# A change to a kernel

A Trainium2 kernel in raw Bass. Each change is traced through the code before it is run; then its result is given, and at the end why.

## The inputs

From the reference program:

~~~python
D_MODEL = 1024
BATCH = 1
SEQ = 2048
DEPTH = 1
DEC_BATCH = 8
DEC_SEQ = 16
PAST_LEN = 256
CHUNK = 64
LEFT_CHUNKS = 8
LEFT_CONTEXT = LEFT_CHUNKS * CHUNK
MIX_WIDTH = D_MODEL
HEAD_DIM = 64
ATT_WIDTH = MIX_WIDTH // 2
RWKV_WIDTH = MIX_WIDTH - ATT_WIDTH
ATT_HEADS = ATT_WIDTH // HEAD_DIM
RWKV_HEADS = RWKV_WIDTH // HEAD_DIM
MAX_REL_DIST = 128
DECAY_LORA = 64
ICLR_LORA = 64
RMS_EPS = 1e-6
GN_EPS = 64e-5
ATT_COLS = 4 * ATT_WIDTH
RWKV_SHIFT_COLS = 3 * RWKV_WIDTH + DECAY_LORA + ICLR_LORA
IN_COLS = ATT_COLS + RWKV_SHIFT_COLS + RWKV_WIDTH
kernel_name = 'hymba_chunkattn_rwkv7_stream_step'
F32 = jnp.float32
_drawn_inputs = setup_inputs
def setup_inputs(seed: int = 0) -> dict:
    key = jax.random.key(seed)
    ks = jax.random.split(key, 24)
    n = lambda i, shape: jax.random.normal(ks[i], shape, F32)
    win = min(LEFT_CONTEXT, PAST_LEN)
    return {
        'x_prompt': n(0, (BATCH, SEQ, D_MODEL)),
        'x_sample': n(1, (DEC_BATCH, DEC_SEQ, D_MODEL)),
        'cache_attn_k': n(2, (DEPTH, DEC_BATCH, ATT_HEADS, win, HEAD_DIM)),
        'cache_attn_v': n(3, (DEPTH, DEC_BATCH, ATT_HEADS, win, HEAD_DIM)),
        'state_rwkv_wkv': 0.1 * n(4, (DEPTH, DEC_BATCH, RWKV_HEADS, HEAD_DIM, HEAD_DIM)),
        'state_rwkv_shift': n(5, (DEPTH, DEC_BATCH, 1, RWKV_SHIFT_COLS)),
        'norm_gain': 1.0 + 0.05 * n(6, (DEPTH, D_MODEL)),
        'w_in': n(7, (DEPTH, D_MODEL, IN_COLS)) * D_MODEL ** -0.5,
        'q_norm_gain': 1.0 + 0.05 * n(8, (DEPTH, HEAD_DIM)),
        'k_norm_gain': 1.0 + 0.05 * n(9, (DEPTH, HEAD_DIM)),
        'rel_pos_bias': 0.1 * n(10, (DEPTH, ATT_HEADS, 2 * MAX_REL_DIST + 1)),
        'shift_mix': jax.random.uniform(ks[11], (DEPTH, RWKV_SHIFT_COLS), F32),
        'decay_base': jax.random.uniform(ks[12], (DEPTH, RWKV_WIDTH), F32, -6.0, -1.0),
        'decay_lora_up': 0.1 * n(13, (DEPTH, DECAY_LORA, RWKV_WIDTH)),
        'iclr_base': 0.1 * n(14, (DEPTH, RWKV_WIDTH)),
        'iclr_lora_up': n(15, (DEPTH, ICLR_LORA, RWKV_WIDTH)) * ICLR_LORA ** -0.5,
        'key_remove_scale': 0.85 + 0.05 * n(16, (DEPTH, RWKV_WIDTH)),
        'key_iclr_scale': 1.0 + 0.05 * n(17, (DEPTH, RWKV_WIDTH)),
        'bonus_scale': 0.1 * n(18, (DEPTH, RWKV_HEADS, HEAD_DIM)),
        'out_norm_gain': 1.0 + 0.05 * n(19, (DEPTH, RWKV_WIDTH)),
        'out_norm_bias': 0.01 * n(20, (DEPTH, RWKV_WIDTH)),
        'w_out': n(21, (DEPTH, MIX_WIDTH, D_MODEL)) * MIX_WIDTH ** -0.5,
    }
def setup_inputs(seed=0):
    import zlib
    import numpy as np
    out = dict(_drawn_inputs(seed))
    spreads = {}
    factors = {'q_norm_gain': 8.0, 'rel_pos_bias': 8.0, 'out_norm_gain': 3.085, 'out_norm_bias': 23.124}
    for name, (base, spread) in spreads.items():
        noise = np.random.default_rng([zlib.crc32(name.encode()), seed]).standard_normal(out[name].shape)
        drawn = base * np.exp(spread * noise) if base else spread * noise
        out[name] = __import__('jax').numpy.asarray(drawn.astype(out[name].dtype))
    for name, factor in factors.items():
        out[name] = (out[name] * factor).astype(out[name].dtype)
    return out
~~~

## The kernel

This version passes the check below. Parts that the changes do not touch are left out, as marked.

~~~python
import math
from contextlib import ExitStack
import concourse.bass as bass
from concourse import mybir
F32 = mybir.dt.float32
F32R = mybir.dt.float32r
ACT = mybir.ActivationFunctionType
ALU = mybir.AluOpType
AX_X = mybir.AxisListType.X
P = 128
D = 1024
KT = D // P
HD = 64
H = 8
PAIRS = H // 2
AW = H * HD
TILES = 16
DEC = TILES
NS, SL = 8, 16
PAST = 256
SLOTS = 5
WIN = SLOTS * P
NEAR = 2 * P
FAR = WIN - NEAR
MAXREL = 128
CH = 64
MASKED = -3.0e38
SCALE = HD ** -0.5
# ... lines 29 to 31 left out
def wait(eng, sem, value):
    if isinstance(value, int) and value <= 0:
        return
    eng.wait_ge(sem, value)
# ... lines 36 to 39 left out
def clear_semaphores(nc, held):
    with nc.Block() as block:
        @block.gpsimd
        def _(pool):
            numbers = sorted(sem.num for sem in held)
            first = numbers[0]
            for now, after in zip(numbers, numbers[1:] + [None]):
                if after != now + 1:
                    pool.sem_clear(range(first, now + 1))
                    first = after
SHARED_W = 37376
AT_X, AT_W, AT_XT, AT_RAW, AT_TEMP = 0, 16384, 24576, 28672, 30720
# ... lines 52 to 56 left out
XS_BLOCKS, V_BLOCKS = (0, 1, 2, 3, 4, 5, 6, 7, 12), (8, 9, 10, 11)
# ... lines 58 to 62 left out
        at = 5 if g == 0 else 0
# ... lines 64 to 71 left out
class Shared:
    def __init__(self, nc, ctx):
        self.nc = nc
        self.base = (nc.sbuf_base + 31) // 32 * 32
        ctx.enter_context(nc.sbuf_tensor("slab", [P, SHARED_W], F32))
        def sem(name):
            return ctx.enter_context(nc.semaphore("n_" + name))
# ... lines 79 to 89 left out
        self.k_stored, self.v_stored, self.new_stored, self.att_stored = (sem(n + "_stored") for n in ("k", "v", "new", "att"))
# ... lines 91 to 98 left out
        self.consts, self.params = self.place("consts", [P, CONST_W], AT_CONSTS), self.place("params", [P, PARAMS_W], AT_PARAMS)
# ... lines 100 to 104 left out
    def place(self, name, shape, word, dt=F32):
        assert word + math.prod(shape[1:]) <= SHARED_W
        return self.nc.alloc_sbuf_tensor_at(name, shape, dt, offset=self.base + 4 * word)
RING = SLOTS + 1
GAIN_AT, QK_GAIN_AT, FAR_AT, K_GAIN_AT, ATT_CONST_W = 0, KT, KT + 2, KT + 2 + H, KT + 2 + H + HD
def attention_phase(nc, io, shared):
    with ExitStack() as ctx:
        def sb(name, shape, dt=F32):
            return ctx.enter_context(nc.sbuf_tensor("a_" + name, shape, dt))
        held = []
        def sem(name):
            held.append(ctx.enter_context(nc.semaphore("a_" + name)))
            return held[-1]
        def bank(name, n=1):
            return ctx.enter_context(nc.psum_tensor("a_ps_" + name, [P, n * 512], F32))
# ... lines 120 to 125 stand in the diff
        w_hi, w_lo = (at(n, [P, KT, QKV], AT_X + i * KT * QKV, F32R) for i, n in enumerate(("w_hi", "w_lo")))
        x_tok = at("x", [P, D], AT_XT)
        xT = [at(f"xT{i}", [P, KT, P], word) for i, word in enumerate((AT_RAW, AT_RAW + D, AT_XT + D))]
        x_hi, x_lo = ([sb(f"x_{n}0", [P, KT, P], F32R), at(f"x_{n}1", [P, KT, P], AT_XT + (2 + i) * D, F32R)]
                      for i, n in enumerate(("hi", "lo")))
        stage = at("stage", [P, 3 * QKV], AT_TEMP)
        probs = [stage[:, i * PAIR_W:(i + 1) * PAIR_W].rearrange("p (e w) -> p e w", e=2) for i in range(2)]
        pT = stage[:, 2 * PAIR_W:3 * PAIR_W].rearrange("p (e j n) -> p e j n", e=2, j=SLOTS)
# ... lines 134 to 149 stand in the diff
        neg_max = [small[:, 4 + 2 * i:6 + 2 * i] for i in range(2)]
        row_sum = [small[:, 8 + 8 * i:16 + 8 * i] for i in range(2)]
# ... lines 152 to 160 stand in the diff
        w_hi_ready, w_lo_ready = sem("w_hi_ready"), sem("w_lo_ready")
        x_loaded, xT_loaded = sem("x_loaded"), [sem(f"xT_loaded{i}") for i in range(3)]
        x_sumsq, x_logms, x_rstd = sem("x_sumsq"), sem("x_logms"), sem("x_rstd")
        rstd_stored, row_loaded, x_by_row, x_normed, xT_stored = sem("rstd_stored"), sem("row_loaded"), sem("x_by_row"), sem("x_normed"), sem("xT_stored")
        x_hi_ready, x_lo_ready = sem("x_hi_ready"), sem("x_lo_ready")
# ... lines 166 to 174 stand in the diff
        k_stored, v_stored, new_stored = shared.k_stored, shared.v_stored, shared.new_stored
        xp, xs = rows_of(io["x_prompt"], D), rows_of(io["x_sample"], D)
# ... lines 177 to 179 left out
            return xs if n == DEC else xp[n * P:(n + 1) * P, :]
        def first_slot(t):
# ... lines 182 to 187 stand in the diff
                wait(sp, x_sumsq, n)
                sp.dma_start(x_tok[:], x_rows(n)).then_inc(x_loaded, 16)
# ... lines 190 to 195 left out
            def load_row(n):
                sp.wait_ge(rstd_stored, 16 * (n + 1))
                wait(sp, x_by_row, n)
                sp.dma_start(row[:], io["rstd"][n].rearrange("(o p) -> o p", o=1).broadcast_to([P, P])).then_inc(row_loaded, 16)
            def load_w(k):
                wait(sp, w_lo_ready, k - RAWS + 1)
                sp.dma_start(w_raw[k % RAWS], io["w_in"][0, k * P:(k + 1) * P, 0:QKV]).then_inc(w_loaded[k % RAWS], 16)
# ... lines 203 to 205 left out
            def store_kv(t):
                rows = slice((t - 12) * P, (t - 11) * P)
                sp.wait_ge(k_kept, t - 11)
                sp.dma_start(io["k_prompt_new"][0, 0, :, rows, :].rearrange("h s d -> s h d"),
                             k_out[:].rearrange("p (h d) -> p h d", h=H)).then_inc(k_stored, 16)
                sp.wait_ge(proj_read, 3 * (t + 1))
                sp.dma_start(io["v_prompt_new"][0, 0, :, rows, :].rearrange("h s d -> s h d"),
                             v[:, t % RING, :].rearrange("p (h d) -> p h d", h=H)).then_inc(v_stored, 16)
# ... lines 214 to 216 left out
            def load_for_projection():
                sp.wait_ge(xT_stored, 16 * (TILES + 1))
                sp.dma_start(shared.raw[0][:].rearrange("p k n -> p (k n)"), io["w_shift"][0]).then_inc(shared.shift_w_loaded[0], 16)
                sp.wait_ge(x_sumsq, DEC + 1)
                sp.wait_ge(proj_ready, 3 * TILES)
# ... lines 222 to 225 left out
            sp.dma_start(consts[:], io["att_consts"]).then_inc(consts_loaded, 16)
# ... lines 227 to 232 left out
            load_x(0)
            for k in range(5, KT):
# ... lines 235 to 243 stand in the diff
            load_x(2)
            for n in range(2):
                store_xT(n)
                load_xT(n + 3)
            for t in range(TILES):
# ... lines 249 to 260 left out
                if t + 5 <= DEC:
                    load_xT(t + 5)
# ... lines 263 to 271 stand in the diff
            store_o(TILES - 1)
        @block.gpsimd
        def _(pool):
            nc.gpsimd.memset(ident[:], 0.0).then_inc(ident_zero, 1)
# ... lines 276 to 282 stand in the diff
                nc.gpsimd.tensor_tensor(x_lo[n % 2][:], xT[n % 3][:], x_hi[n % 2][:].bitcast(F32), ALU.subtract).then_inc(x_lo_ready, 1)
            def norm_x(n):
                pool.wait_ge(row_loaded, 16 * (n + 1))
                pool.wait_ge(x_lo_ready, n + 1)
                by_token = row[:].rearrange("p (o n) -> p o n", o=1).broadcast_to([P, KT, P])
                nc.gpsimd.tensor_tensor(xT[n % 3][:], xT[n % 3][:], by_token, ALU.mult).then_inc(x_by_row, 1)
                pool.wait_ge(x_by_row, n + 1)
                gain = gainT.rearrange("p (k o) -> p k o", o=1).broadcast_to([P, KT, P])
                nc.gpsimd.tensor_tensor(xT[n % 3][:], xT[n % 3][:], gain, ALU.mult).then_inc(x_normed, 1)
            def keep_k(n):
                pool.wait_ge(qk_scaled, 2 * n + 2)
                wait(pool, k_stored, 16 * (n - 12))
                gain = k_gain.rearrange("p (o d) -> p o d", o=1).broadcast_to([P, H, HD])
# ... lines 296 to 311 stand in the diff
            norm_x(1)
            for t in range(TILES):
# ... lines 314 to 322 left out
        def _(act):
            act.preload_act_table_set(ACT_TABLES)
            def norm_stats(n):
# ... lines 326 to 331 left out
                nc.scalar.activation(logms, sumsq, ACT.Ln, scale=1.0 / D, bias=eps).then_inc(x_logms, 1)
                act.wait_ge(x_logms, n + 1)
                nc.scalar.activation(rstd[:, n:n + 1], logms, ACT.Exp, scale=-0.5).then_inc(x_rstd, 1)
            def split_hi(n):
                act.wait_ge(xT_loaded[n % 3], 16 * (n // 3 + 1))
                wait(act, proj_ready, 3 * (n - 1))
                nc.scalar.activation(x_hi[n % 2][:], xT[n % 3][:], ACT.Copy).then_inc(x_hi_ready, 1)
            def split_w(k):
                act.wait_ge(w_loaded[k % RAWS], 16 * (k // RAWS + 1))
                nc.scalar.activation(w_hi[:, k, :], w_raw[k % RAWS], ACT.Copy, scale=gainT[:, k:k + 1]).then_inc(w_hi_ready, 1)
            def product(n, g):
                return ps_s[:, g * 512:(g + 1) * 512] if n == 0 else ps_proj[:]
            def read_qk(n, g):
                act.wait_ge(proj_ready, 3 * n + g + 1)
                wait(act, qk_turned, 2 * (n - 1) + g + 1)
# ... lines 347 to 349 left out
                nc.scalar.activation(qk[:, g, :], product(n, g), ACT.Copy, scale=rstd[:, n:n + 1]).then_inc(proj_read, 1)
            def read_v(n):
                act.wait_ge(proj_ready, 3 * n + 3)
                wait(act, pv_done, NP * (n - 1))
                act.wait_ge(x_rstd, n + 1)
                nc.scalar.activation(v[:, n % RING, :], product(n, 2), ACT.Copy, scale=rstd[:, n:n + 1]).then_inc(proj_read, 1)
# ... lines 356 to 361 stand in the diff
                wait(act, qk_scaled, 2 * n + g - 1)
                nc.scalar.activation(qk_rstd[:, g * H:(g + 1) * H], qk_ss[:, g * H:(g + 1) * H], ACT.Ln, scale=1.0 / HD, bias=eps).then_inc(qk_logms, 1)
                act.wait_ge(qk_logms, 2 * n + g + 1)
                nc.scalar.activation(qk_rstd[:, g * H:(g + 1) * H], qk_rstd[:, g * H:(g + 1) * H], ACT.Exp, scale=-0.5).then_inc(qk_rstd_ready, 1)
# ... lines 366 to 378 stand in the diff
                if c == 0:
                    wait(act, inv_ready, t - 1)
                for e in range(2):
                    nc.scalar.activation(probs[s % 2][:, e, lo * P:WIN], probs[s % 2][:, e, lo * P:WIN], ACT.Exp,
                                         bias=neg_max[s % 2][:, e:e + 1],
                                         accum_out=row_sum[t % 2][:, 2 * c + e:2 * c + e + 1]).then_inc(p_ready, 1)
            def read_pT(t, c):
                s, lo = NP * t + c, first_slot(t)
                act.wait_ge(p_turned, s + 1)
                wait(act, pv_done, s)
                if lo < SLOTS - 1:
                    nc.scalar.activation(pT[:, :, lo:SLOTS - 1, :].rearrange("p e j n -> p e (j n)"),
                                         ps_p[:].rearrange("p (e n) -> p e n", e=2)[:, :, lo * P:OLD], ACT.Copy)
                nc.scalar.activation(pT[:, :, SLOTS - 1, :], ps_newest, ACT.Copy).then_inc(pT_ready, 1)
            def read_oT(t):
                act.wait_ge(pv_done, NP * (t + 1))
                wait(act, o_turned, t)
                nc.scalar.activation(oT[:], ps_out[:].rearrange("p (c n) -> p c n", c=NP), ACT.Copy).then_inc(oT_ready, 1)
            def split_shift_w():
                act.wait_ge(shared.shift_w_loaded[0], 16)
                act.wait_ge(proj_ready, 3 * (DEC + 1))
                nc.scalar.activation(shared.shift_w_first[0][:, 0], shared.raw[0][:], ACT.Copy).then_inc(shared.shift_w_hi, 1)
            def split_shift_x(k):
                act.wait_ge(shared.shift_x_loaded, 16)
                nc.scalar.activation(shared.shift_x_first[0][:, k], shared.shift_x[:, :, k, :], ACT.Copy).then_inc(shared.shift_x_hi, 1)
# ... lines 404 to 461 left out
        def _(dve):
            def split_lo():
                dve.wait_ge(x_hi_ready, 1)
                nc.vector.tensor_tensor(x_lo[0][:], xT[0][:], x_hi[0][:].bitcast(F32), ALU.subtract).then_inc(x_lo_ready, 1)
            def split_w(k):
                dve.wait_ge(w_hi_ready, k + 1)
                nc.vector.scalar_tensor_tensor(out=w_lo[:, k, :], in0=w_raw[k % RAWS], scalar=gainT[:, k:k + 1], in1=w_hi[:, k, :].bitcast(F32),
                                               op0=ALU.mult, op1=ALU.subtract).then_inc(w_lo_ready, 1)
            def sum_qk(n, g):
                dve.wait_ge(qk_sq, 2 * n + g + 1)
                wait(dve, qk_rstd_ready, 2 * n + g - 1)
                nc.vector.tensor_reduce(qk_ss[:, g * H:(g + 1) * H], qk_sq_out[:].rearrange("p (h d) -> p h d", h=H), AX_X,
                                        ALU.add).then_inc(qk_summed, 1)
            def scale_qk(n, g):
                dve.wait_ge(qk_rstd_ready, 2 * n + g + 1)
# ... lines 477 to 495 stand in the diff
                wait(dve, out_ready, t)
                nc.vector.reciprocal(row_inv, row_sum[t % 2]).then_inc(inv_ready, 1)
            def normalise(t):
# ... lines 499 to 501 left out
                inv = row_inv.rearrange("p (h o) -> p h o", o=1).broadcast_to([P, H, HD])
                nc.vector.tensor_tensor(o_tok[:], ps_turn[:].rearrange("p (h d) -> p h d", h=H), inv,
                                        ALU.mult).then_inc(out_ready, 1)
            def split_shift_w():
                dve.wait_ge(shared.shift_w_hi, 1)
                nc.vector.tensor_tensor(shared.shift_w_first[1][:, 0], shared.raw[0][:], shared.shift_w_first[0][:, 0].bitcast(F32),
                                        ALU.subtract).then_inc(shared.shift_w_lo, 1)
            def split_shift_x(k):
                dve.wait_ge(shared.shift_x_hi, k + 1)
                nc.vector.tensor_tensor(shared.shift_x_first[1][:, k], shared.shift_x[:, :, k, :], shared.shift_x_first[0][:, k].bitcast(F32),
                                        ALU.subtract).then_inc(shared.shift_x_lo, 1)
# ... lines 513 to 515 left out
            for k in range(KT):
                split_w(k)
# ... lines 518 to 523 stand in the diff
                if t > 1:
                    normalise(t - 2)
# ... lines 526 to 528 left out
                sum_qk(t + 1, 0)
                scale_qk(t + 1, 0)
# ... lines 531 to 537 stand in the diff
            for k in range(4):
                split_shift_x(k)
            normalise(TILES - 1)
        @block.tensor
        def _(pe):
            def first_projection():
                pe.wait_ge(x_hi_ready, 1)
                pe.wait_ge(x_lo_ready, 1)
                for k in range(KT):
                    pe.wait_ge(w_lo_ready, k + 1)
                    for g in range(3):
                        for i, (a, w) in enumerate(((x_hi, w_hi), (x_hi, w_lo), (x_lo, w_hi))):
                            mm = nc.tensor.matmul(ps_s[:, g * 512:(g + 1) * 512], a[0][:, k, :], w[:, k, g * AW:(g + 1) * AW],
# ... lines 551 to 553 left out
            def projection(n):
                for g in range(3):
                    for k in range(KT):
                        for i, (a, w) in enumerate(((x_hi, w_hi), (x_hi, w_lo), (x_lo, w_hi))):
# ... lines 558 to 563 left out
                            mm = nc.tensor.matmul(ps_proj[:], a[n % 2][:, k, :], w[:, k, g * AW:(g + 1) * AW],
                                                  start=(k == 0 and i == 0), stop=(k == KT - 1 and i == 2))
                            if k == KT - 1 and i == 2:
                                mm.then_inc(proj_ready, 1)
# ... lines 568 to 574 stand in the diff
                    last = nc.tensor.transpose(ps_turn[:, c * P:(c + 1) * P], qk[:, g, c * P:(c + 1) * P], ident[:])
                last.then_inc(qk_turned, 1)
# ... lines 577 to 600 stand in the diff
                wait(pe, pT_ready, s)
                for e in range(2):
# ... lines 603 to 609 stand in the diff
            def weigh_values(t, c):
                lo = first_slot(t)
                pe.wait_ge(pT_ready, NP * t + c + 1)
# ... lines 613 to 615 left out
                for j in range(lo, SLOTS):
                    for e in range(2):
                        h = 2 * c + e
                        mm = nc.tensor.matmul(ps_out[e * HD:(e + 1) * HD, c * P:(c + 1) * P],
                                              v[:, ring(t, j), h * HD:(h + 1) * HD], pT[:, e, j, :],
                                              start=(j == lo), stop=(j == SLOTS - 1))
# ... lines 622 to 628 stand in the diff
                last.then_inc(o_turned, 1)
            pe.wait_ge(ident_ready, 1)
            first_projection()
            ahead = projection(1)
            def fill(n):
                for _ in range(n):
                    next(ahead, None)
# ... lines 636 to 638 left out
            for t in range(TILES):
# ... lines 640 to 698 left out
def rwkv_projection_phase(nc, io, shared):
    with ExitStack() as ctx:
        def sb(name, shape, dt=F32):
            return ctx.enter_context(nc.sbuf_tensor("j_" + name, shape, dt))
        held = []
        def sem(name):
            held.append(ctx.enter_context(nc.semaphore("j_" + name)))
            return held[-1]
        def at(name, shape, word, dt=F32):
            return shared.place("j_" + name, shape, word, dt)
        W_PARTS = ((0, SHIFT_W0, AT_W), (4, 7, AT_TEMP), (7, SHIFT_TILES, None))
        def weights(n, i):
# ... lines 711 to 716 left out
            first = V_BLOCKS[0] - W_PARTS[2][0]
# ... lines 718 to 723 left out
        w_raw, xT = shared.raw, shared.shift_x
# ... lines 725 to 744 left out
        def first(g):
# ... lines 746 to 769 left out
        def kept(eng):
            eng.wait_ge(shared.k_stored, 16 * 4)
            eng.wait_ge(shared.v_stored, 16 * 4)
            eng.wait_ge(shared.new_stored, 16 * 4)
        @block.sync
        def _(sp):
            def load_w(b):
                sp.dma_start(w_raw[b % 2][:].rearrange("p k n -> p (k n)"), io["w_shift"][W_ORDER[b]]).then_inc(w_loaded[b % 2], 16)
            def load_x(g):
                n = tiles_of(g)
                sp.dma_start(xT[:, 0:n].rearrange("p a k n -> p a (k n)"),
                             io["xT"][first(g):first(g) + n].rearrange("a p k n -> p a (k n)")).then_inc(x_loaded, 16)
            def load_gate_w(i):
                wait(sp, shared.gate_w_lo, i)
                sp.dma_start(w_raw[0][:].rearrange("p k n -> p (k n)"), io["w_gate"][i]).then_inc(shared.gate_w_loaded[i % 2], 16)
# ... lines 785 to 809 left out
            for b in range(2, SHIFT_TILES):
                sp.wait_ge(w_lo_ready, b - 1)
                if b == 6:
                    sp.wait_ge(shared.att_stored, 16 * TILES)
# ... lines 814 to 817 left out
            sp.dma_start(v_share[:], io["shift_v"][0:1, :].broadcast_to([P, AW])).then_inc(mix_loaded, 16)
            for g in range(GROUPS + 1):
                for q, m, c, a, j, i in units(g):
# ... lines 821 to 834 left out
                    if g == GROUPS and c == 4:
# ... lines 836 to 841 left out
                        sp.dma_start(w_raw[1][:].rearrange("p k n -> p (k n)"), io["w_gate"][5]).then_inc(shared.gate_w_loaded[1], 16)
                        sp.wait_ge(v_raw_stored, 16 * (DEC + 1))
                        sp.dma_start(io["shift_v_new"][0:1, :], io["v_raw"][TILES * P:TILES * P + 1, :]).then_inc(last_stored, 16)
# ... lines 845 to 849 left out
                if g < GROUPS:
# ... lines 851 to 853 left out
                    if g == 1:
                        load_gate_w(0)
                        sp.dma_start(w_raw[1][:], io["xT"][0]).then_inc(shared.gate_x_loaded[0], 16)
# ... lines 857 to 861 left out
        def _(pool):
# ... lines 863 to 865 left out
            nc.gpsimd.tensor_scalar(rest[:], shift_in[:, :, 0], -1.0, 1.0, ALU.mult, ALU.add).then_inc(rest_ready, 1)
            pool.wait_ge(mix_loaded, 32)
            for q, (g, c, a) in enumerate(SHIFT_UNITS):
# ... lines 869 to 873 left out
                nc.gpsimd.tensor_tensor(v_prev[:], v_prev[:], v_raw[t % 2], ALU.subtract).then_inc(v_less, 1)
# ... lines 875 to 878 left out
                nc.gpsimd.tensor_tensor(v_raw[t % 2], v_prev[:], v_raw[t % 2], ALU.add).then_inc(v_mixed, 1)
        @block.scalar
        def _(act):
            def split_w(b):
                act.wait_ge(w_loaded[b % 2], 16 * (b // 2 + 1))
                nc.scalar.activation(w_hi[W_ORDER[b]], w_raw[b % 2][:], ACT.Copy).then_inc(w_hi_ready, 1)
            def split_x(g, k):
# ... lines 886 to 891 left out
                nc.scalar.activation(x_hi[g % 2][:, k, 0:n, :], xT[:, 0:n, k, :], ACT.Copy).then_inc(x_hi_ready, 1)
            def store(q):
                g, c, a = SHIFT_UNITS[q]
                n = tiles_of(g)
                if c is not None:
                    act.wait_ge(mixed[q % 2], mixes(q) + 1)
                    act.dma_start(io["xs_T"][c, :, first(g) * P:(first(g) + n) * P], out[q % 2][:, 0:n * P]).then_inc(stored[q % 2], 16)
            def split_gate_w(i):
# ... lines 900 to 903 left out
                nc.scalar.activation(gate_hi[:, 0, 2 * i:2 * i + 2, :], w_raw[0][:].rearrange("p k n -> p (k n)").rearrange("p (k n) -> p k n", k=2),
                                     ACT.Copy).then_inc(shared.gate_w_hi, 1)
            def split_gate_x():
                act.wait_ge(shared.gate_x_loaded[0], 16)
                nc.scalar.activation(gate_x_hi[:], w_raw[1][:], ACT.Copy).then_inc(shared.gate_x_hi, 2)
# ... lines 909 to 958 left out
        def _(dve):
# ... lines 960 to 962 left out
            def split_x(g, k):
                n, hi = tiles_of(g), x_hi[g % 2]
# ... lines 965 to 1028 left out
    at = [next(r, None) for r in runs]
    while any(a is not None for a in at):
        i = min((a, i) for i, a in enumerate(at) if a is not None)[1]
        at[i] = next(runs[i], None)
def rwkv_phase(nc, io, shared):
    with ExitStack() as ctx:
        def sb(name, shape, dt=F32):
            return ctx.enter_context(nc.sbuf_tensor("r_" + name, shape, dt))
        held = []
        def sem(name):
            held.append(ctx.enter_context(nc.semaphore("r_" + name)))
            return held[-1]
# ... lines 1041 to 1049 left out
        NCH = P // CH
        UNITS = NCH * PAIRS
        NB = NS // NCH
        def at(name, shape, word, dt=F32):
            return shared.place("r_" + name, shape, word, dt)
        consts, params = shared.consts, shared.params
# ... lines 1056 to 1098 left out
        def bank(name):
            return ctx.enter_context(nc.psum_tensor("r_ps_" + name, [P, 512], F32))
        ps_job = [bank("job0"), bank("job1")]
        ps_level, ps_s = ctx.enter_context(nc.psum_tensor("r_ps_level", [P, NCH * 512], F32)), bank("s")
# ... lines 1103 to 1113 left out
        def side(n, g):
# ... lines 1115 to 1132 left out
        def half(i):
# ... lines 1134 to 1499 left out
        def _(act):
            act.wait_ge(set_up, 5)
            def mix(t, u, mode):
# ... lines 1503 to 1528 left out
                for c in range(PAIRS):
                    last = nc.scalar.activation(fac[:, pair_cols(c)], a_gate[:, pair_cols(c)], ACT.Identity, bias=kiclr_rest[:, c:c + 1],
                                                scale=param("key_iclr_scale")[:, c:c + 1])
# ... lines 1532 to 1902 left out
        def _(pe):
# ... lines 1904 to 2122 left out
            def gates(t, u, mode):
                for j, blocks in enumerate(GATE_BLOCKS):
                    first = 0
# ... lines 2126 to 2182 left out
def output_phase(nc, io, shared):
    with ExitStack() as ctx:
        def sb(name, shape, dt=F32):
            return ctx.enter_context(nc.sbuf_tensor("o_" + name, shape, dt))
        def sem(name):
            return ctx.enter_context(nc.semaphore("o_" + name))
# ... lines 2189 to 2194 left out
        def at(name, shape, word, dt=F32):
            return shared.place("o_" + name, shape, word, dt)
# ... lines 2197 to 2203 left out
        qT, knT, v_n = sb("qT", [P, PAIRS, P]), sb("knT", [P, PAIRS, P]), sb("vn", [P, AW])
# ... lines 2205 to 2212 left out
        ps_s = ctx.enter_context(nc.psum_tensor("o_ps_s", [P, 512], F32))
# ... lines 2214 to 2222 left out
        scored, biased, max_ready, p_ready = sem("scored"), sem("biased"), sem("max_ready"), sem("p_ready")
# ... lines 2224 to 2333 left out
        def _(dve):
# ... lines 2335 to 2343 left out
            def add(t, j):
# ... lines 2345 to 2350 left out
            def place_queries():
                dve.wait_ge(new_loaded, 16 * 6)
                dve.wait_ge(q_zero, 1)
                for i in range(2):
                    half = slice(i * HD, (i + 1) * HD)
# ... lines 2356 to 2531 left out
    arrays, io = {}, {}
# ... lines 2533 to 2535 left out
        io[name] = nc.dram_tensor(f"in_{name}", a.shape, F32, kind="ExternalInput").ap()
    for name, a in laid_out({n: _np.asarray(a) for n, a in inputs.items()}).items():
        arrays[f"in_{name}"] = a
        io[name] = nc.dram_tensor(f"in_{name}", a.shape, F32, kind="ExternalInput").ap()
    for name, shape in _OUTS:
        io[name] = nc.dram_tensor(f"out_{name}", shape, F32, kind="ExternalOutput").ap()
    for name, shape in _SCRATCH:
        io[name] = nc.dram_tensor(f"scratch_{name}", shape, F32, kind="Internal").ap()
# ... lines 2544 to 2546 left out
~~~

## The check

Each version is built for the chip and then run in the instruction-level simulator with its race detector on. The run must end, and the outputs must be finite and agree with the reference within bounds. A version can fail by a data race, a semaphore race, a deadlock, NaN or inf, wrong values, a read of memory that it has not written, or a refusal by the build. The simulator fills memory that was never written with NaN and refuses most reads of bytes that still belong to an earlier tile.

## Change 1, to the kernel above

~~~diff
--- before.py
+++ after.py
@@ -120,6 +120,8 @@
         QKV = 3 * AW
         NP = 4
         OLD = WIN - P
+        FIRST_NEAR = FAR // P
+        MAIN = 3
         PAIR_W = 2 * WIN
         def at(name, shape, word, dt=F32):
             return shared.place("a_" + name, shape, word, dt)
@@ -134,16 +136,26 @@
         ident = sb("ident", [P, P])
         consts = sb("consts", [P, ATT_CONST_W])
         gainT, k_gain = consts[:, GAIN_AT:GAIN_AT + KT], consts[:, K_GAIN_AT:K_GAIN_AT + HD]
-        old_bias, new_bias = sb("old_bias", [P, H, OLD]), sb("new_bias", [P, H, P])
+        far_mask, near_bias = sb("far_mask", [P, FAR]), sb("near_bias", [P, H, NEAR])
         qk, qk_sq_out = at("qk", [P, 2, AW], AT_TEMP + 3 * QKV), at("qk_sq", [P, AW], AT_TEMP + 3 * QKV + 2 * AW)
-        k_out = sb("k_out", [P, AW])
-        qT = [sb("qT0", [P, NP, P]), at("qT1", [P, NP, P], AT_TEMP + 3 * QKV + 3 * AW)]
+        k_out = qk_sq_out
+        KT_WORDS = NP * SLOTS * P
+        split_base = (nc.sbuf_base + 31) // 32 * 32
+        sb("split", [P, 2 * KT_WORDS + 3 * AW])
+        def split_at(name, shape, word, dt):
+            return nc.alloc_sbuf_tensor_at("a_" + name, shape, dt, offset=split_base + 4 * word)
+        qT_hi = [split_at("qT_hi0", [P, NP, P], 2 * KT_WORDS, F32R), at("qT_hi1", [P, NP, P], AT_TEMP + 3 * QKV + 3 * AW, F32R)]
+        qT_lo = [split_at(f"qT_lo{i}", [P, NP, P], 2 * KT_WORDS + (1 + i) * AW, F32R) for i in range(2)]
+        qT_sample = split_at("qT_sample", [P, NP, P], 2 * KT_WORDS, F32)
         rstd, row = sb("rstd", [P, DEC + 1]), sb("row", [P, P])
-        kT = sb("kT", [P, NP, RING, P])
+        kT_hi, kT_lo = (split_at(f"kT_{n}", [P, NP, SLOTS, P], i * KT_WORDS, F32R) for i, n in enumerate(("hi", "lo")))
+        kT_sample = split_at("kT_sample", [P, NP, SLOTS, P], 0, F32)
         v = sb("v", [P, RING, AW])
-        kT_words, v_words = kT[:].rearrange("p c r n -> p (c r n)"), v[:].rearrange("p r n -> p (r n)")
-        w_raw = [words[:, i * QKV:(i + 1) * QKV] for words, n in ((stage, 3), (kT_words, 2), (v_words, 2)) for i in range(n)]
+        kT_words = [split_at(f"kT_words{i}", [P, KT_WORDS], i * KT_WORDS, F32) for i in range(2)]
+        v_words = v[:].rearrange("p r n -> p (r n)")
+        w_raw = [words[:, i * QKV:(i + 1) * QKV] for words, n in ((stage, 3), (kT_words[0], 1), (kT_words[1], 1), (v_words, 2)) for i in range(n)]
         RAWS = len(w_raw)
+        sb("above_projection", [P, P])
         oT, o_tok = sb("oT", [P, NP, P]), sb("o", [P, H, HD])
         small = sb("small", [P, 80])
         sumsq, logms, eps = (small[:, i:i + 1] for i in range(3))
@@ -152,9 +164,9 @@
         row_inv = small[:, 24:32]
         qk_ss, qk_rstd = small[:, 32:48], small[:, 48:64]
         ps_proj, ps_s, ps_p, ps_turn, ps_out = bank("proj"), bank("s", 3), bank("p", 2), bank("turn"), bank("out")
-        ps_old = ps_s[:, 0:2 * OLD].rearrange("p (e n) -> p e n", e=2)
-        ps_new = ps_s[:, 2 * OLD:2 * WIN].rearrange("p (e n) -> p e n", e=2)
-        ps_newest = ps_s[:, 2 * WIN:2 * WIN + 2 * P].rearrange("p (e n) -> p e n", e=2)
+        main_banks = ps_s[:, 0:2 * 512].rearrange("p (e n) -> p e n", e=2)
+        ps_main, ps_newest = main_banks[:, :, 0:MAIN * P], main_banks[:, :, MAIN * P:(MAIN + 1) * P]
+        ps_side = ps_s[:, 2 * 512:3 * 512].rearrange("p (e n) -> p e n", e=2)
         consts_loaded, bias_loaded, bias_less, bias_ready = sem("consts_loaded"), sem("bias_loaded"), sem("bias_less"), sem("bias_ready")
         ident_zero, ident_ready, eps_ready, mask_zero = sem("ident_zero"), sem("ident_ready"), sem("eps_ready"), sem("mask_zero")
         w_loaded = [sem(f"w_loaded{i}") for i in range(RAWS)]
@@ -166,9 +178,9 @@
         proj_ready, proj_read = sem("proj_ready"), sem("proj_read")
         qk_sq, qk_summed, qk_logms = sem("qk_sq"), sem("qk_summed"), sem("qk_logms")
         qk_rstd_ready, qk_scaled, k_kept = sem("qk_rstd"), sem("qk_scaled"), sem("k_kept")
-        qk_turned, qkT_ready = sem("qk_turned"), sem("qkT_ready")
-        new_biased, old_biased = sem("new_biased"), sem("old_biased")
-        new_scored, scored, max_ready = sem("new_scored"), sem("scored"), sem("max_ready")
+        qk_turned, qkT_hi_ready, qkT_lo_ready = sem("qk_turned"), sem("qkT_hi_ready"), sem("qkT_lo_ready")
+        biased = sem("biased")
+        side_scored, scored, max_ready = sem("side_scored"), sem("scored"), sem("max_ready")
         p_ready, p_turned, pT_ready, pv_done = sem("p_ready"), sem("p_turned"), sem("pT_ready"), sem("pv_done")
         oT_ready, o_turned = sem("oT_ready"), sem("o_turned")
         inv_ready, out_ready, out_stored = sem("inv_ready"), sem("out_ready"), shared.att_stored
@@ -182,6 +194,21 @@
             return max(SLOTS - 1 - t, 0)
         def ring(t, j):
             return (t - (SLOTS - 1) + j) % RING
+        def side_steps(s):
+            return max(s - NP * MAIN, 0)
+        def spans(t, a, b):
+            found, j = [], a
+            while j < b:
+                slot = (t + 1 + j) % SLOTS
+                n = min(b - j, (MAIN if slot < MAIN else SLOTS) - slot)
+                found.append((j, j + n, ps_main[:, :, slot * P:(slot + n) * P] if slot < MAIN else ps_side[:, :, (slot - MAIN) * P:(slot - MAIN + n) * P]))
+                j += n
+            return found
+        def bias_steps(t):
+            lo = first_slot(t)
+            return [spans(t, lo, FIRST_NEAR), spans(t, max(lo, FIRST_NEAR), SLOTS)]
+        def biases(s):
+            return sum(NP * sum(map(len, bias_steps(t))) for t in range(s // NP)) + (s % NP and s % NP * sum(map(len, bias_steps(s // NP))))
         @block.sync
         def _(sp):
             def load_x(n):
@@ -235,9 +262,7 @@
                 load_w(k)
             load_x(1)
             load_xT(2)
-            sp.wait_ge(mask_zero, 1)
-            sp.dma_start(old_bias[:, :, FAR:OLD], io["near_bias"][:, :, 0:P]).then_inc(bias_loaded, 16)
-            sp.dma_start(new_bias[:], io["near_bias"][:, :, P:NEAR]).then_inc(bias_loaded, 16)
+            sp.dma_start(near_bias[:], io["near_bias"]).then_inc(bias_loaded, 16)
             for n in range(2):
                 store_rstd(n)
                 load_row(n)
@@ -263,9 +288,9 @@
             load_for_projection()
             sp.wait_ge(k_kept, DEC - 11)
             sp.dma_start(io["k_new"], k_out[:]).then_inc(new_stored, 16)
-            sp.wait_ge(qkT_ready, 2 * (DEC + 1))
-            sp.dma_start(io["qT_new"], qT[DEC % 2][:]).then_inc(new_stored, 16)
-            sp.dma_start(io["kT_new"], kT[:, :, DEC % RING, :]).then_inc(new_stored, 16)
+            sp.wait_ge(qkT_hi_ready, 2 * (DEC + 1))
+            sp.dma_start(io["qT_new"], qT_sample[:]).then_inc(new_stored, 16)
+            sp.dma_start(io["kT_new"], kT_sample[:, :, DEC % SLOTS, :]).then_inc(new_stored, 16)
             sp.wait_ge(proj_read, 3 * (DEC + 1))
             sp.dma_start(io["v_new"], v[:, DEC % RING, :]).then_inc(new_stored, 16)
             store_o(TILES - 2)
@@ -276,7 +301,7 @@
             pool.wait_ge(ident_zero, 1)
             nc.gpsimd.affine_select(out=ident[:], in_=ident[:], compare_op=ALU.not_equal, fill=1.0, base=0,
                                     pattern=[[-1, P]], channel_multiplier=1).then_inc(ident_ready, 1)
-            nc.gpsimd.memset(old_bias[:], 0.0).then_inc(mask_zero, 1)
+            nc.gpsimd.memset(far_mask[:], 0.0).then_inc(mask_zero, 1)
             def split_lo(n):
                 pool.wait_ge(x_hi_ready, n + 1)
                 wait(pool, proj_ready, 3 * (n - 1))
@@ -296,16 +321,16 @@
                 nc.gpsimd.tensor_tensor(k_out[:].rearrange("p (h d) -> p h d", h=H),
                                         qk[:, 1, :].rearrange("p (h d) -> p h d", h=H), gain, ALU.mult).then_inc(k_kept, 1)
             pool.wait_ge(mask_zero, 1)
+            nc.gpsimd.memset(far_mask[CH:P, 0:CH], MASKED).then_inc(bias_ready, 1)
+            pool.wait_ge(bias_ready, 1)
             pool.wait_ge(x_lo_ready, 1)
             split_lo(1)
             pool.wait_ge(consts_loaded, 16)
-            pool.wait_ge(bias_loaded, 32)
-            far = consts[:, FAR_AT:FAR_AT + H].rearrange("p (h o) -> p h o", o=1).broadcast_to([P, H, P])
-            nc.gpsimd.tensor_tensor(old_bias[:, :, FAR:OLD], old_bias[:, :, FAR:OLD], far, ALU.subtract).then_inc(bias_less, 1)
-            nc.gpsimd.tensor_tensor(new_bias[:], new_bias[:], far, ALU.subtract).then_inc(bias_less, 1)
-            pool.wait_ge(bias_less, 2)
-            nc.gpsimd.memset(old_bias[CH:P, :, 0:CH], MASKED).then_inc(bias_ready, 1)
-            nc.gpsimd.memset(new_bias[0:CH, :, P - CH:P], MASKED).then_inc(bias_ready, 1)
+            pool.wait_ge(bias_loaded, 16)
+            far = consts[:, FAR_AT:FAR_AT + H].rearrange("p (h o) -> p h o", o=1).broadcast_to([P, H, NEAR])
+            nc.gpsimd.tensor_tensor(near_bias[:], near_bias[:], far, ALU.subtract).then_inc(bias_less, 1)
+            pool.wait_ge(bias_less, 1)
+            nc.gpsimd.memset(near_bias[0:CH, :, NEAR - CH:NEAR], MASKED).then_inc(bias_ready, 1)
             pool.wait_ge(bias_ready, 2)
             norm_x(0)
             pool.wait_ge(x_normed, 1)
@@ -356,6 +381,7 @@
             def square_qk(n, g):
                 act.wait_ge(proj_read, 3 * n + g + 1)
                 wait(act, qk_summed, 2 * n + g)
+                wait(act, k_stored, 16 * (n - 12))
                 nc.scalar.activation(qk_sq_out[:], qk[:, g, :], ACT.Square).then_inc(qk_sq, 1)
             def qk_stats(n, g):
                 act.wait_ge(qk_summed, 2 * n + g + 1)
@@ -366,13 +392,15 @@
             def read_qT(n):
                 act.wait_ge(qk_turned, 2 * n + 1)
                 wait(act, scored, NP * (n - 1))
-                nc.scalar.activation(qT[n % 2][:], ps_turn[:].rearrange("p (c n) -> p c n", c=NP), ACT.Copy,
-                                     scale=consts[:, QK_GAIN_AT:QK_GAIN_AT + 1]).then_inc(qkT_ready, 1)
+                out = qT_hi[n % 2][:] if n < DEC else qT_sample[:]
+                nc.scalar.activation(out, ps_turn[:].rearrange("p (c n) -> p c n", c=NP), ACT.Copy,
+                                     scale=consts[:, QK_GAIN_AT:QK_GAIN_AT + 1]).then_inc(qkT_hi_ready, 1)
             def read_kT(n):
                 act.wait_ge(qk_turned, 2 * n + 2)
-                wait(act, scored, NP * (n - 1))
-                nc.scalar.activation(kT[:, :, n % RING, :], ps_turn[:].rearrange("p (c n) -> p c n", c=NP), ACT.Copy,
-                                     scale=consts[:, QK_GAIN_AT + 1:QK_GAIN_AT + 2]).then_inc(qkT_ready, 1)
+                wait(act, scored, NP * n)
+                out = kT_hi[:, :, n % SLOTS, :] if n < DEC else kT_sample[:, :, n % SLOTS, :]
+                nc.scalar.activation(out, ps_turn[:].rearrange("p (c n) -> p c n", c=NP), ACT.Copy,
+                                     scale=consts[:, QK_GAIN_AT + 1:QK_GAIN_AT + 2]).then_inc(qkT_hi_ready, 1)
             def exps(t, c):
                 s, lo = NP * t + c, first_slot(t)
                 act.wait_ge(max_ready, s + 1)
@@ -477,19 +505,33 @@
                 r = qk_rstd[:, g * H:(g + 1) * H].rearrange("p (h o) -> p h o", o=1).broadcast_to([P, H, HD])
                 x = qk[:, g, :].rearrange("p (h d) -> p h d", h=H)
                 nc.vector.tensor_tensor(x, x, r, ALU.mult).then_inc(qk_scaled, 1)
+            def qT_rest(n):
+                dve.wait_ge(qkT_hi_ready, 2 * n + 1)
+                wait(dve, scored, NP * (n - 1))
+                nc.vector.scalar_tensor_tensor(out=qT_lo[n % 2][:], in0=ps_turn[:].rearrange("p (c n) -> p c n", c=NP),
+                                               scalar=consts[:, QK_GAIN_AT:QK_GAIN_AT + 1], in1=qT_hi[n % 2][:].bitcast(F32),
+                                               op0=ALU.mult, op1=ALU.subtract).then_inc(qkT_lo_ready, 1)
+            def kT_rest(n):
+                dve.wait_ge(qkT_hi_ready, 2 * n + 2)
+                wait(dve, scored, NP * n)
+                nc.vector.scalar_tensor_tensor(out=kT_lo[:, :, n % SLOTS, :], in0=ps_turn[:].rearrange("p (c n) -> p c n", c=NP),
+                                               scalar=consts[:, QK_GAIN_AT + 1:QK_GAIN_AT + 2], in1=kT_hi[:, :, n % SLOTS, :].bitcast(F32),
+                                               op0=ALU.mult, op1=ALU.subtract).then_inc(qkT_lo_ready, 1)
             def bias_and_max(t, c):
                 s, lo = NP * t + c, first_slot(t)
                 out = probs[s % 2]
                 wait(dve, p_turned, s - 1)
                 dve.wait_ge(scored, s + 1)
-                nc.vector.scalar_tensor_tensor(out=out[:, :, OLD:WIN], in0=ps_new, scalar=SCALE, in1=new_bias[:, 2 * c:2 * c + 2, :],
-                                               op0=ALU.mult, op1=ALU.add).then_inc(new_biased, 1)
-                if lo * P < OLD:
-                    nc.vector.scalar_tensor_tensor(out=out[:, :, lo * P:OLD], in0=ps_old[:, :, lo * P:OLD], scalar=SCALE,
-                                                   in1=old_bias[:, 2 * c:2 * c + 2, lo * P:OLD], op0=ALU.mult,
-                                                   op1=ALU.add).then_inc(old_biased, 1)
-                    dve.wait_ge(old_biased, s + 1 - NP)
-                dve.wait_ge(new_biased, s + 1)
+                masks = far_mask[:].rearrange("p (o n) -> p o n", o=1).broadcast_to([P, 2, FAR])
+                far, near = bias_steps(t)
+                for a, b, product in far:
+                    nc.vector.scalar_tensor_tensor(out=out[:, :, a * P:b * P], in0=product, scalar=SCALE, in1=masks[:, :, a * P:b * P],
+                                                   op0=ALU.mult, op1=ALU.add).then_inc(biased, 1)
+                for a, b, product in near:
+                    nc.vector.scalar_tensor_tensor(out=out[:, :, a * P:b * P], in0=product, scalar=SCALE,
+                                                   in1=near_bias[:, 2 * c:2 * c + 2, a * P - FAR:b * P - FAR],
+                                                   op0=ALU.mult, op1=ALU.add).then_inc(biased, 1)
+                dve.wait_ge(biased, biases(s + 1))
                 nc.vector.tensor_reduce(neg_max[s % 2], out[:, :, lo * P:WIN], AX_X, ALU.max, negate=True).then_inc(max_ready, 1)
             def invert(t):
                 dve.wait_ge(p_ready, 2 * NP * (t + 1))
@@ -518,6 +560,8 @@
             for g in range(2):
                 sum_qk(0, g)
                 scale_qk(0, g)
+            qT_rest(0)
+            kT_rest(0)
             dve.wait_ge(bias_ready, 2)
             for t in range(TILES):
                 bias_and_max(t, 0)
@@ -531,7 +575,11 @@
                 bias_and_max(t, 2)
                 sum_qk(t + 1, 1)
                 scale_qk(t + 1, 1)
+                if t + 1 < DEC:
+                    qT_rest(t + 1)
                 bias_and_max(t, 3)
+                if t + 1 < DEC:
+                    kT_rest(t + 1)
             split_shift_w()
             normalise(TILES - 2)
             invert(TILES - 1)
@@ -568,7 +616,8 @@
                             yield
             def turn_qk(n, g):
                 pe.wait_ge(qk_scaled, 2 * n + g + 1)
-                wait(pe, qkT_ready, 2 * n + g)
+                wait(pe, qkT_hi_ready, 2 * n + g)
+                wait(pe, qkT_lo_ready, min(2 * n + g, 2 * DEC))
                 if g == 0:
                     wait(pe, out_ready, n - 2)
                 for c in range(NP):
@@ -577,24 +626,34 @@
             def scores(t, c):
                 s, lo = NP * t + c, first_slot(t)
                 if c == 0:
-                    pe.wait_ge(qkT_ready, 2 * t + 2)
+                    pe.wait_ge(qkT_lo_ready, 2 * t + 2)
                     if t == 0:
                         pe.wait_ge(proj_read, 3)
-                wait(pe, new_biased, s)
-                wait(pe, old_biased, s - NP)
+                wait(pe, biased, biases(s))
                 wait(pe, pT_ready, s - 1)
-                def product(e, a, b, out):
-                    half, r = slice(e * HD, (e + 1) * HD), ring(t, a)
-                    return nc.tensor.matmul(out, qT[t % 2][half, c, :], kT[half, c, r:r + b - a, :].rearrange("p j n -> p (j n)"),
-                                            start=True, stop=True)
-                product(0, SLOTS - 1, SLOTS, ps_new[:, 0, :]).then_inc(new_scored, 1)
-                cut = next((j for j in range(lo + 1, SLOTS - 1) if ring(t, j) == 0), SLOTS - 1)
-                for a, b in ((lo, cut), (cut, SLOTS - 1)):
-                    for e in (1, 0):
-                        if a < b:
-                            product(e, a, b, ps_old[:, e, a * P:b * P])
-                pe.wait_ge(new_scored, s + 1)
-                product(1, SLOTS - 1, SLOTS, ps_new[:, 1, :]).then_inc(scored, 1)
+                slots = min(t + 1, SLOTS)
+                main, side = min(slots, MAIN), max(slots - MAIN, 0)
+                q, k = (qT_hi[t % 2], qT_hi[t % 2], qT_lo[t % 2]), (kT_hi, kT_lo, kT_hi)
+                def main_product(e, i):
+                    half = slice(e * HD, (e + 1) * HD)
+                    return nc.tensor.matmul(ps_main[:, e, 0:main * P], q[i][half, c, :], k[i][half, c, 0:main, :].rearrange("p j n -> p (j n)"),
+                                            start=i == 0, stop=i == 2)
+                def side_product(e, i):
+                    half = slice(e * HD, (e + 1) * HD)
+                    return nc.tensor.matmul(ps_side[:, e, 0:side * P], q[i][half, c, :], k[i][half, c, MAIN:slots, :].rearrange("p j n -> p (j n)"),
+                                            start=i == 0, stop=i == 2)
+                for i in range(3):
+                    if side:
+                        first = side_product(0, i)
+                    main_product(1, i)
+                if side:
+                    first.then_inc(side_scored, 1)
+                    pe.wait_ge(side_scored, side_steps(s + 1))
+                for i in range(3):
+                    if side:
+                        side_product(1, i)
+                    last = main_product(0, i)
+                last.then_inc(scored, 1)
             def turn_probs(t, c):
                 s, lo = NP * t + c, first_slot(t)
                 pe.wait_ge(p_ready, 2 * s + 2)
@@ -603,7 +662,7 @@
                     for j in range(lo, SLOTS):
                         if j < SLOTS - 1:
                             nc.tensor.transpose(ps_p[:, e * 512 + j * P:e * 512 + (j + 1) * P], probs[s % 2][:, e, j * P:(j + 1) * P], ident[:])
-                pe.wait_ge(new_biased, min(s + 2, NP * TILES))
+                pe.wait_ge(biased, biases(min(s + 2, NP * TILES)))
                 for e in range(2):
                     last = nc.tensor.transpose(ps_newest[:, e, :], probs[s % 2][:, e, OLD:WIN], ident[:])
                 last.then_inc(p_turned, 1)
@@ -622,7 +681,8 @@
                 mm.then_inc(pv_done, 1)
             def turn_o(t):
                 pe.wait_ge(oT_ready, t + 1)
-                pe.wait_ge(qkT_ready, min(2 * (t + 2), 2 * DEC) + 2)
+                pe.wait_ge(qkT_hi_ready, min(2 * (t + 2), 2 * DEC) + 2)
+                pe.wait_ge(qkT_lo_ready, min(2 * (t + 2) + 2, 2 * DEC))
                 wait(pe, out_ready, t if t == TILES - 1 else 0)
                 for c in range(NP):
                     last = nc.tensor.transpose(ps_turn[:, c * P:(c + 1) * P], oT[:, c, :], ident[:])
~~~

### Trace

1. The diff in order.
- Constants: `FIRST_NEAR = FAR // P` = 3 and `MAIN = 3`.
- SBUF: `far_mask` and `near_bias` replace `old_bias`/`new_bias`. `k_out` becomes an alias of `qk_sq_out`. q and k become F32R hi/lo pairs, all but `qT_hi1` inside `split`, and k's ring shrinks from 6 to 5 slots. `w_raw` moves with it, and a 128-word pad is added.
- PSUM: `ps_s` is viewed as two main banks (384 score columns, then `ps_newest`) and one side bank.
- Semaphores: `qkT_hi_ready`, `qkT_lo_ready`, `biased`, `side_scored`.
- SP and Pool: one bias load, new sample stores, new masks.
- ACT: a `k_stored` wait in `square_qk`; `read_kT` waits for `NP * n`.
- DVE: `qT_rest`, `kT_rest`, and bias by spans.
- PE: three products per score, and new waits in `turn_qk`, `turn_probs` and `turn_o`.

2. Space. Removed words: 4096 + 1024 + 512 + 512 + 3072 = 9216. Added: 384 + 2048 + (5120 + 1536) + 128 = 9216. The total is unchanged. `split_base` uses the same rounding as `Shared.base`. Inside `split`, kT_hi is 0–2559, kT_lo 2560–5119, qT_hi0 5120–5631, qT_lo0 5632–6143 and qT_lo1 6144–6655. These are disjoint and fill it exactly.

3. Raw weights. `RAWS` stays 3+1+1+2 = 7, and each kT half holds 2560 words against the 1536 needed. Could kT_hi be written over a raw tile still being read? `read_kT(0)` needs `qk_turned` 2, which follows the first projection, which waits `w_lo_ready` 8. All raw reads are over.

4. Spans. Tile t-4+j sits in slot (t+1+j)%5, and `kT_hi[:, :, n % SLOTS, :]` writes tile n at n%5, so they agree.
- t=0: lo=4, far is empty, near is j=4 in slot 0: one span.
- t=4: far is slots 0–2 (main), near is slots 3–4 (side columns 0–255).
- t=7: far is j=0,1 in slots 3,4 (side) and j=2 in slot 0; near is slots 1–2.
- t=15: j=0 is slot 1; far is slots 1–2 and 3; near is slots 4 and 0.
Every `near_bias` column is `a * P - FAR`, from 0 to 256. `biases` counts exactly these instructions, and at s=64 the `and` yields 0, so the last index is not touched.

5. Unwritten slots. At t=2 PE multiplies slots 0–2; at t=3 main covers 3 and side 1. Only `min(t + 1, SLOTS)` slots are named, all written. Spans read only those columns.

6. Accumulation bits. Each bank has 2 KiB per partition. Bank 2 holds both heads' side products. Does the second head's `start` clear the first's bits? The first loop finishes `side_product(0, 2)` before any `side_product(1, 0)`, so nothing accumulates afterwards. Banks 1 and 0 each hold one open group. The trailing transposes into `ps_newest` do not accumulate.

7. Row tiles. Heads 0 and 1 use different partition halves, and the Trainium skill's PSUM page warns that two row tiles writing one bank at once collide. In bank 2, `pe.wait_ge(side_scored, side_steps(s + 1))` separates them: at s=12 the value is 1, at s=63 it is 52, and each step with a side increments once. Main products use bank 1 for head 1 and bank 0 for head 0. The next step's `side_product(0, 0)` waits `biases(s)`, after DVE has read everything, including the product behind `scored`. Closed by those waits.

8. `ps_newest` shares banks 0 and 1 with scores. `turn_probs(s)` waits for step s+1's biases, so DVE is out. `scores(s+2)` waits `pT_ready` s+1, so ACT has finished reading. DVE reads step s+2 only after that. No two engines meet in a bank.

9. q and k reuse. `qT_hi`/`qT_lo` of n replace n-2, and `scored >= 4(n-1)` covers it. k slot n%5 held tile n-5, last used by tile n-1; `scored >= 4n` on both ACT and DVE covers it. For n=16, qT_sample shares qT_hi0 (tile 14, finished) and kT_sample slot 1 waits for 64. The sample values are full F32 through F32 names, and the stores wait `qkT_hi_ready` 34.

10. `qT_rest` waits for ACT's hi, so they do not overlap. `turn_qk(n, g)` waits hi and lo at 2n+g, with lo capped at 32, the total of 16 tiles. `turn_o(14)` waits hi 34 and lo 32; `turn_o(0)` waits 6 and 6. `scores` waits lo 2t+2, behind the last hi. Values are reachable.

11. Do the new waits form a cycle? `turn_qk(t+1, 1)` needs `qT_rest(t+1)`, which stands before `bias_and_max(t, 3)` and directly after `scale_qk(t+1, 1)`, already required. `kT_rest(t+1)` stands after `bias_and_max(t, 3)`, whose `scored` 4t+4 is exactly its own need. ACT's `read_kT(t+1)` needs `scores(t, 3)`, which needs `read_pT(t, 1)` earlier on ACT. ACT's loop lines are left out, so this order is not shown; no cycle appears in what is printed.

12. The `k_out` alias. `keep_k(12)` waits `qk_scaled` 26, which follows both sums of tile 12, so the squares have been read. `square_qk(13, 0)` waits `k_stored` 16, tile 12's store; `square_qk(16, 0)` waits 64. The race closes. It does require `store_kv(t)` to be reachable on SP before ACT goes on with tile t+1; those SP and Pool loop lines are left out. After the phase, words 36352–36863 fall in the projection's `AT_TEMP` weights (30720–36863). The `kept` helper waits `new_stored` 64, but its calls are left out.

13. Masks. `far_mask` is zeroed, then rows 64–127 of columns 0–63 are masked after `mask_zero`. `near_bias` is loaded (16), reduced by `far`, then rows 0–63 of the last 64 columns masked. `bias_ready` reaches 2 and DVE waits for 2. The old arrays gave the same numbers. Each new DVE operation has one PSUM input and one SBUF tensor, which is legal.

14. Precision. q and k use hi·hi + hi·lo + lo·hi, as the projection does; the dropped lo·lo term is tiny. The score matmuls' outputs have at most 384 columns, under a bank.

15. Weighing. No printed line yields a fault. The riskiest new access is `k_out` over `qk_sq_out`, closed by `wait(act, k_stored, 16 * (n - 12))`. What remains is the unseen queue order around that wait and `read_kT`, and the unseen calls of `kept`. The forecast is a pass, with deadlock as the main residual.

Verdict before the run: it passes the check (chance of passing: 73 in 100).

### Result

The version passed the check. It also gave the right result on a Trainium2 chip.

## Why change 1 passed

A near version read memory that it had not written, or went out of bounds:

~~~text
RuntimeError: Attempt to read data for sbuf tensor a_o (id: 62) accessed memory that's potentially conflicting with
  - j_last_cols (line 761, 
~~~

From that version to this one:

~~~diff
--- before.py
+++ after.py
@@ -156,4 +156,5 @@
         w_raw = [words[:, i * QKV:(i + 1) * QKV] for words, n in ((stage, 3), (kT_words[0], 1), (kT_words[1], 1), (v_words, 2)) for i in range(n)]
         RAWS = len(w_raw)
+        sb("above_projection", [P, P])
         oT, o_tok = sb("oT", [P, NP, P]), sb("o", [P, H, HD])
         small = sb("small", [P, 80])
~~~

The easiest place to break was the address of `o_tok`, which DMAs still read while the projection phase is already running. The sync queue of that phase waits for `shared.att_stored, 16 * TILES` at `b == 6` of its weight loop, and no earlier wait for it is printed, so the phase boundary itself seems not to wait for the last attention stores.

The line that keeps this right is `sb("above_projection", [P, P])`. In front of `oT` and `o_tok` the change removes 4096 + 1024 + 512 + 512 + 3072 = 9216 words per partition. It adds 384 + 2048 + 6656 = 9088, and the pad supplies the missing 128. `a_o` therefore keeps the address it had in the passing kernel, above the projection phase's buffers.

The near version lacks only that line, so `a_o` lies 128 words, or 512 bytes, lower. Its message reports a read of `a_o` in conflict with `j_last_cols`, a buffer of the projection phase. The reader is likely the store of attention output; the message excerpt does not name the instruction. The declaration of `j_last_cols` is left out, so the exact overlap rests on the message.

The rule comes from the message and the check: bytes still to be read may not be given to another tensor unless its writes are ordered after that read.

The trace in hindsight. The forecast was right, but the trace did not name the main risk. Step 2 holds the deciding count: "Removed words: 4096 + 1024 + 512 + 512 + 3072 = 9216", with 9216 added. It treats this as a space total and never asks what `a_o` may overlap after the phase ends. Step 15 puts the risk at `k_out` over `qk_sq_out`; the near run shows that the placement of `a_o` was also a live risk. Steps 11 and 12 rested partly on left-out queue loops and on the unseen calls of `kept`. The pass settles for the simulator that the run ends with that order; the chip's right result is stated separately.

To carry over. When a change resizes buffers in a phase whose last stores overlap the next phase, compare the addresses of the buffers still being read with the next phase's tensors, beyond checking that the total fits.
